# A change to a kernel

A Trainium2 kernel in Tile for eight cores. Each change is traced through the code before it is run; then its result is given, and at the end why.

## The inputs

From the reference program:

~~~python
D_MODEL = 1024
BATCH = 1
SEQ = 2048
DEPTH = 1
HEAD_DIM = 64
SB_HEADS = 8
SB_WIDTH = SB_HEADS * HEAD_DIM
DIFF_HEADS = 4
DIFF_QK_WIDTH = DIFF_HEADS * 2 * HEAD_DIM
DIFF_V_DIM = 2 * HEAD_DIM
DIFF_WIDTH = DIFF_HEADS * DIFF_V_DIM
BLOCK_Q = 128
NORM_EPS = 1e-6
SPLIT_SIZES = (SB_WIDTH, SB_WIDTH, SB_WIDTH, SB_WIDTH,
               DIFF_QK_WIDTH, DIFF_QK_WIDTH, DIFF_WIDTH, DIFF_WIDTH,
               D_MODEL, D_MODEL)
IN_COLS = sum(SPLIT_SIZES)
kernel_name = "stickbreak_diffattn_gated_hybrid"
_drawn_inputs = setup_float32
def setup_float32(seed: int = 0) -> dict:
    key = jax.random.key(0)
    ks = jax.random.split(key, 14)
    f32 = jnp.float32
    nrm = lambda k, shape, s: jax.random.normal(k, shape, f32) * s
    return {
        "x": nrm(ks[0], (BATCH, SEQ, D_MODEL), 1.0),
        "pre_norm_g": 1.0 + nrm(ks[1], (DEPTH, D_MODEL), 0.02),
        "w_in": nrm(ks[2], (DEPTH, D_MODEL, IN_COLS), D_MODEL ** -0.5),
        "b_gate": nrm(ks[3], (DEPTH, 2 * D_MODEL), 0.02),
        "lambda_q1": nrm(ks[4], (DEPTH, HEAD_DIM), 0.1),
        "lambda_k1": nrm(ks[5], (DEPTH, HEAD_DIM), 0.1),
        "lambda_q2": nrm(ks[6], (DEPTH, HEAD_DIM), 0.1),
        "lambda_k2": nrm(ks[7], (DEPTH, HEAD_DIM), 0.1),
        "subln_g": 1.0 + nrm(ks[8], (DEPTH, DIFF_V_DIM), 0.02),
        "w_o_sb": nrm(ks[9], (DEPTH, SB_WIDTH, D_MODEL), SB_WIDTH ** -0.5),
        "w_o_diff": nrm(ks[10], (DEPTH, DIFF_WIDTH, D_MODEL), DIFF_WIDTH ** -0.5),
        "w_out": nrm(ks[11], (DEPTH, D_MODEL, D_MODEL), D_MODEL ** -0.5),
        "post_norm_g": 1.0 + nrm(ks[12], (DEPTH, D_MODEL), 0.02),
    }
def setup_float32(seed=0):
    import zlib
    import numpy as np
    out = dict(_drawn_inputs(seed))
    spreads = {}
    factors = {'b_gate': 8.0,
     'lambda_k1': 3.14,
     'lambda_q2': 3.304,
     'subln_g': 4.951,
     'post_norm_g': 4.086}
    for name, (base, spread) in spreads.items():
        noise = np.random.default_rng([zlib.crc32(name.encode()), seed]).standard_normal(out[name].shape)
        drawn = base * np.exp(spread * noise) if base else spread * noise
        out[name] = __import__('jax').numpy.asarray(drawn.astype(out[name].dtype))
    for name, factor in factors.items():
        out[name] = (out[name] * factor).astype(out[name].dtype)
    return out
def setup_inputs():
    return {k: jnp.asarray(v).astype(jnp.bfloat16) for k, v in setup_float32(0).items()}
~~~

## The kernel

This version passes the check below. Parts that the changes do not touch are left out, as marked.

~~~python
import contextlib
from types import SimpleNamespace
import numpy as np
import concourse.bass as bass
from concourse import mybir
from concourse.libnrt import PhysicalAddress
from concourse.replica_groups import get_dma_mask_from_physical, logical_to_physical_core_id
AF = mybir.ActivationFunctionType
ALU = mybir.AluOpType
AX = mybir.AxisListType
BF = mybir.dt.bfloat16
F16 = mybir.dt.float16
F32 = mybir.dt.float32
I32 = mybir.dt.int32
GROUPS = [list(range(8))]
NEG = -30000.0
EPS = 1e-6
SAFE_BITS = int(np.float32(48.0).view(np.int32))
def input_shard_spec():
    return {}
def _const_table():
    i = np.arange(128)
    l, j = i[:, None], i[None, :]
    eye = (l == j).astype(np.float32)
    tri = (l >= j).astype(np.float32)
    shift = (l == j - 1).astype(np.float32) - eye
    carry = ((l == 127) & (j == 0)).astype(np.float32)
    last = np.broadcast_to(l == 127, (128, 128)).astype(np.float32)
    m_sb = (l < j).astype(np.float32)
    m_dt = np.where(l > j, NEG, 0.0)
    m_dr = np.where(j > l, NEG, 0.0)
    return np.concatenate([eye, tri, shift, carry, last, m_sb, m_dt, m_dr], 1).astype(np.float16)
def _aug_table():
    pos = np.arange(2048)
    lo, hi, one, zero = pos % 128, pos // 128 * 128, np.ones(2048), np.zeros(2048)
    per_core = []
    for core in range(8):
        s = 2.0 ** (-2.0 * (core // 2 + 1))
        k = np.stack([one, s * lo, s * hi, one, one])
        q = np.stack([zero, one, one, -s * lo, -s * hi])
        per_core.append(np.concatenate([k, q], 1))
    return np.stack(per_core).astype(np.float16)
def _chunks(blocks):
    pairs = [(b, kb) for b in blocks for kb in range(b, -1, -1)]
    return [pairs[i:i + 4] for i in range(0, len(pairs), 4)]
PIECES = {1: 2, 0: 4}
CH = {1: _chunks(range(8, 16)), 0: _chunks(range(0, 8))}
def kernel(tc, ins, outs):
    nc = tc.nc
    E = mybir.EngineType
    pid = nc.sync.partition_id()
# ... lines 52 to 56 left out
    with es:
        cst = es.enter_context(tc.sbuf_pool(name="cst", bufs=1))
# ... lines 59 to 61 left out
        ct = cst.tile([128, 8, 128], F16, name="ct")
        nc.scalar.dma_start(out=ct[:, 0, :], in_=ctab[:, 0:128])
        eye, tri, shift, carry, last, m_sb, m_dt, m_dr = (ct[:, i, :] for i in range(8))
        pg = cst.tile([128, 8], BF, name="pg")
        nc.scalar.dma_start(out=pg[:], in_=ins["pre_norm_g"][0, :].rearrange("(d p) -> p d", p=128))
        sg = cst.tile([128, 128], BF, name="sg")
        nc.scalar.dma_start(out=sg[:], in_=ins["subln_g"][0:1, :].to_broadcast([128, 128]))
        lamv = cst.tile([128, 4, 64], BF, name="lamv")
        xin = cst.tile([128, 2, 1024], BF, name="xin")
        for h in range(2):
            nc.sync.dma_start(out=xin[:, h, :], in_=x[0, bass.ds(pid * 128 + h * 1024, 128), :])
        wz = [rp.tile([128, 8, 512], BF, name=f"wz{i}") for i in range(2)]
        wg = [cst.tile([128, 2, 8, 512], BF, name=f"wg{i}") for i in range(2)]
        wqk = cst.tile([128, 8, 256], BF, name="wqk")
        wv = cst.tile([128, 8, 128], BF, name="wv")
# ... lines 77 to 81 left out
        kT = cst.tile([128, 2048], F16, name="kT")
        qT = cst.tile([128, 2048], F16, name="qT")
        kS = cst.tile([128, 2048], F16, name="kS")
        qS = cst.tile([128, 2048], F16, name="qS")
        sqt = cst.tile([128, 2, 512], BF, name="sqt")
        own = cst.tile([128, 2, 8, 128], BF, name="own")
        hTs = [cst.tile([128, 8, 8, 128], BF, name=f"hT{h}") for h in range(2)]
        eyeb = cst.tile([128, 128], BF, name="eyeb")
        nc.vector.tensor_copy(eyeb[:], eye)
        epsc = cst.tile([128, 2], F32, name="epsc")
        nc.vector.memset(epsc[:, 0:1], EPS)
        nc.vector.memset(epsc[:, 1:2], 4 * EPS)
        pgf = cst.tile([128, 8], F32, name="pgf")
        zro = cst.tile([128, 8], F32, name="zro")
        nc.vector.memset(zro[:], 0.0)
        bd = cst.tile([128, 2, 128], BF, name="bd")
        vtx = cst.tile([128, 16, 64], BF, name="vtx")
        vrx = cst.tile([128, 16, 64], BF, name="vrx")
        vs = cst.tile([128, 16, 65], F16, name="vs")
        dv = cst.tile([128, 16, 65], F16, name="dv")
        va = cst.tile([128, 16, 129], BF, name="va")
        G = cst.tile([128, 16, 17], F32, name="G")
        gT = cst.tile([128, 16, 256], F16, name="gT")
        zs = cst.tile([128, 2, 512], BF, name="zs")
        zd = cst.tile([128, 2, 4, 128], BF, name="zd")
        lam = cst.tile([128, 4], F32, name="lam")
        bg = cst.tile([128, 16], BF, name="bg")
        bgf = cst.tile([128, 16], F32, name="bgf")
        png = cst.tile([128, 1024], BF, name="png")
        mx = cst.tile([128, 8], F32, name="mx")
        mxb = cst.tile([128, 1], BF, name="mxb")
        with tc.psum_pool(name="pp", bufs=1) as pp:
            ss = cst.tile([128, 2], F32, name="ss")
            rstd = cst.tile([128, 2], F32, name="rstd")
            nc.vector.tensor_copy(pgf[:], pg[:])
            for h in range(2):
                sq = rp.tile([128, 1024], BF, name="sq", bufs=2)
                nc.vector.scalar_tensor_tensor(out=sq[:], in0=xin[:, h, :], scalar=1.0, in1=xin[:, h, :], op0=ALU.mult, op1=ALU.mult, accum_out=ss[:, h:h + 1])
                nc.scalar.activation(rstd[:, h:h + 1], ss[:, h:h + 1], AF.Sqrt, scale=1.0 / 1024, bias=epsc[:, 0:1])
                nc.vector.reciprocal(rstd[:, h:h + 1], rstd[:, h:h + 1])
                hn = rp.tile([128, 1024], BF, name="hn", bufs=2)
                nc.vector.tensor_scalar(out=hn[:], in0=xin[:, h, :], scalar1=rstd[:, h:h + 1], scalar2=None, op0=ALU.mult)
                tp = pp.tile([128, 8, 128], BF, name="tp", tag="pj", bufs=4)
                for d in range(8):
                    nc.tensor.transpose(tp[:, d, :], hn[:, d * 128:(d + 1) * 128], eyeb[:])
                nc.vector.tensor_tensor(out=own[:, h, 0:4], in0=tp[:, 0:4], in1=pg[:, 0:4].unsqueeze(2).to_broadcast([128, 4, 128]), op=ALU.mult)
                for d in range(4, 8):
                    nc.scalar.activation(own[:, h, d], tp[:, d], AF.Copy, scale=pgf[:, d:d + 1])
            with tc.collective(replica_groups=GROUPS, shared_outs=[t[:] for t in hTs], sems=4) as cc:
                parts = [(h, slice(d, d + 4)) for h in range(2) for d in (0, 4)]
                incs = [cc.remote_dma_broadcast_einops(hTs[h][:, :, ds], own[:, h, ds], remote_sem=sem, repeat="R p d f -> S p R d f") for (h, ds), sem in zip(parts, cc.sems)]
                for (h, ds), sem, inc in zip(parts, cc.sems, incs):
                    cc.wait_inc(sem, inc, acquire=[hTs[h][:, :, ds]])
            nc.vector.tensor_copy(wv[0:1, 0, 0:1], own[0:1, 1, 0, 0:1])
            nc.sync.dma_start(out=wv[:, :, 0:64], in_=w_r[:, :, bass.ds(pid * 64 + 1024, 64)])
# ... lines 137 to 142 left out
            for i, n in enumerate(("lambda_q1", "lambda_k1", "lambda_q2", "lambda_k2")):
                nc.sync.dma_start(out=lamv[:, i, :], in_=ins[n][0:1, :].to_broadcast([128, 64]))
            nc.sync.dma_start(out=png[:], in_=ins["post_norm_g"][0:1, :].to_broadcast([128, 1024]))
            nc.gpsimd.memset(va[:, :, 128:129], 1.0)
            nc.gpsimd.memset(G[:], 1.0)
            nc.gpsimd.memset(vs[:, :, 64:65], 0.0)
            nc.gpsimd.tensor_copy(dv[:, :, 64:65], ct[:, 0, 0:1].unsqueeze(1).to_broadcast([128, 16, 1]))
            nc.gpsimd.memset(bd[:], 0.0)
            nc.gpsimd.memset(bd[0:64, 0, 0:64], 8.0)
            nc.gpsimd.memset(bd[64:128, 0, 64:128], 0.125)
            nc.gpsimd.memset(bd[:, 1, :], 1.0 / 128)
            def zproj(h, i):
                zp = pp.tile([128, 512], F32, name="zp", tag="pj", bufs=4)
                for d in range(8):
                    nc.tensor.matmul(zp[:], lhsT=own[:, h, d, :], rhs=wz[i][:, d, :], start=d == 0, stop=d == 7)
                th = wk.tile([128, 512], F32, name="th", bufs=1)
                nc.scalar.activation(th[:], zp[:], AF.Tanh, scale=0.5)
                if i == 0:
                    nc.vector.scalar_tensor_tensor(out=zs[:, h], in0=th[:], scalar=1.0, in1=zp[:], op0=ALU.add, op1=ALU.mult)
                else:
                    nc.vector.scalar_tensor_tensor(out=th[:], in0=th[:], scalar=1.0, in1=zp[:], op0=ALU.add, op1=ALU.mult)
                    nc.vector.scalar_tensor_tensor(out=zd[:, h], in0=th[:].rearrange("p (a b) -> p a b", a=4), scalar=0.4, in1=sg[:].unsqueeze(1).to_broadcast([128, 4, 128]), op0=ALU.mult, op1=ALU.mult)
            for i in range(2):
                for h in range(2):
                    zproj(h, i)
            rowp.__exit__(None, None, None)
            spp = es.enter_context(tc.sbuf_pool(name="spp", bufs=1, reuse_waits="tile"))
            sps = {h: spp.tile([128, sum(len(c) for c in CH[h]) * 128], F16, name=f"sp{h}") for h in range(2)}
            def proj(t):
                hT, s0 = hTs[t // 2], 4 * (t % 2)
                sl = slice(t * 512, t * 512 + 512)
                pss = {}
                def mm(m, ds):
                    if m not in pss:
                        pss[m] = pp.tile([128, 4, 128], F32, name="ps", tag="pj", bufs=4)
                    ps = pss[m]
                    for d in ds:
                        nc.tensor.matmul(ps[:], lhsT=wqk[:, d, m * 128:m * 128 + 128], rhs=hT[:, s0:s0 + 4, d, :], start=d == 0, stop=d == 7)
                def qk(m, dst, dstS, ds=range(8)):
                    mm(m, ds)
                    psf = pss[m][:].rearrange("p a b -> p (a b)")
                    sc = 0.125 if m == 0 else 1.0
                    nc.vector.tensor_scalar(out=dst[0:64, sl], in0=psf[0:64], scalar1=sc, scalar2=None, op0=ALU.mult)
                    nc.scalar.activation(dstS[64:128, sl], psf[64:128], AF.Copy, scale=sc)
                    if t < 2:
                        nc.scalar.activation(dstS[0:64, sl], psf[64:128], AF.Copy, scale=sc)
                    else:
                        nc.vector.tensor_scalar(out=dstS[0:64, sl], in0=psf[64:128], scalar1=sc, scalar2=None, op0=ALU.mult)
                    r0 = 64 * m
                    nc.vector.tensor_tensor(out=sqt[r0:r0 + 64, t % 2, :], in0=dst[0:64, sl], in1=dst[0:64, sl], op=ALU.mult)
                def v():
                    pv = pp.tile([128, 4, 128], F32, name="pv", tag="pj", bufs=4)
                    for i in range(4):
                        for d in range(8):
                            nc.tensor.matmul(pv[:, i, :], lhsT=hT[:, s0 + i, d, :], rhs=wv[:, d, :], start=d == 0, stop=d == 7)
                    b = slice(4 * t, 4 * t + 4)
                    nc.vector.tensor_scalar(out=vs[:, b, 0:64], in0=pv[:, :, 0:64], scalar1=0.5, scalar2=None, op0=ALU.mult)
                    nc.vector.tensor_copy(vtx[:, b, :], pv[:, :, 64:128])
                def diff():
                    pd = pp.tile([128, 4, 64], F32, name="pd", tag="pj", bufs=4)
                    for i in range(4):
                        b = 4 * t + i
                        nc.tensor.matmul(pd[:, i, :], lhsT=shift, rhs=vs[:, b, 0:64], start=True, stop=b == 0)
                        if b:
                            nc.tensor.matmul(pd[:, i, :], lhsT=carry, rhs=vs[:, b - 1, 0:64], start=False, stop=True)
                    nc.vector.tensor_copy(dv[:, 4 * t:4 * t + 4, 0:64], pd[:])
                def bound():
                    sqs = sqt[:, t % 2, :]
                    pb = pp.tile([128, 512], F32, name="pb", tag="pj", bufs=4)
                    nc.tensor.matmul(pb[:], lhsT=bd[:, 0, :], rhs=sqs, start=True, stop=True)
                    nc.vector.reduce_max(mx[:, t:t + 1], pb[:], axis=AX.X)
                return [lambda **a: qk(0, qT, qS, **a), lambda **a: qk(1, kT, kS, **a), v, diff, bound, mm]
            def zbatch(cs):
                zz = [pp.tile([128, 4, 128], F32, name="z", tag="z", bufs=4) for _ in cs]
                for c in range(0, len(cs), 2):
                    for i in range(4):
                        for r, (h, ch), z in zip((0, 64), cs[c:c + 2], zz[c:c + 2]):
                            if i < len(CH[h][ch]):
                                b, kb = CH[h][ch][i]
                                nc.tensor.matmul(z[:, i, :], lhsT=kS[r:r + 64, kb * 128:kb * 128 + 128], rhs=qS[r:r + 64, b * 128:b * 128 + 128], start=True, stop=True)
                for (h, ch), z in zip(cs, zz):
                    pairs = CH[h][ch]
                    n = len(pairs)
                    nc.scalar.activation(sps[h][:, ch * 512:ch * 512 + n * 128].rearrange("p (a b) -> p a b", b=128), z[:, 0:n, :], AF.Softplus)
                    for i, (b, kb) in enumerate(pairs):
                        if b == kb:
                            blk = sps[h][:, ch * 512 + i * 128:ch * 512 + i * 128 + 128]
                            nc.gpsimd.tensor_tensor(out=blk, in0=blk, in1=m_sb, op=ALU.mult)
# ... lines 231 to 233 left out
            rcv = [{lo: cst.tile([128, 8, w], F16, name=f"rcv{h}{lo}") for lo, w in ((0, 64), (64, 128))} for h in range(2)]
# ... lines 235 to 240 left out
            nc.gpsimd.tensor_scalar(out=bgf[:], in0=bg[:], scalar1=0.5, scalar2=None, op0=ALU.mult)
            def weave(a, b):
                o, j = [], 0
                for i, f in enumerate(a):
                    o.append(f)
                    while j * len(a) < (i + 1) * len(b):
                        o.append(b[j])
                        j += 1
                return o
            (q0, k0, v0, d0, b0, m0), (q1, k1, v1, d1, b1, m1), (q2, k2, v2, d2, b2, _), (q3, k3, v3, d3, b3, _) = pr
            gps = []
            def early_gate(c):
                gp = pp.tile([128, 2, 128], F32, name="gpe", tag="pj", bufs=4)
                for d in range(8):
                    nc.tensor.matmul(gp[:], lhsT=wg[0][:, 0, d, c * 128:c * 128 + 128], rhs=own[:, :, d, :], start=d == 0, stop=d == 7)
                gps.append(gp)
            order = [lambda m=m, i=i: m(i, range(4)) for m in (m0, m1) for i in range(2)]
            order += [lambda f=f: f(ds=range(4, 8)) for f in (q0, k0, q1, k1)]
            order += weave([q2, k2, v0, d0, b0], zb[:2]) + weave([q3, k3, v1, d1, b1], zb[2:5])
            order += weave([v3, v2, b3, d3, d2, b2, lambda: early_gate(0), lambda: early_gate(1)], zb[5:])
            with tc.manual_schedule(engines={E.PE, E.Activation, E.DVE}):
                for f in order:
                    f()
                nc.vector.reduce_max(mx[:, 4:5], mx[:, 0:4], axis=AX.X)
                nc.vector.tensor_copy(mxb[:], mx[:, 4:5])
                pf = pp.tile([128, 1], F32, name="pf", tag="pj", bufs=4)
                nc.tensor.matmul(pf[:], lhsT=bd[:, 1, :], rhs=mxb[:], start=True, stop=True)
                nc.vector.tensor_copy(mx[:, 5:6], pf[:])
                for c, gp in enumerate(gps):
                    nc.scalar.activation(gT[:, c, :].rearrange("p (a b) -> p a b", a=2), gp[:], AF.Tanh, scale=0.5, bias=bgf[:, c:c + 1])
            wo = hTs[0][:].rearrange("p a b c -> p (a b c)").rearrange("p (m k d) -> p m k d", m=2, k=4)
            wout = hTs[1][:].rearrange("p a b c -> p (a b c)").rearrange("p (k d) -> p k d", k=8)
            nc.sync.dma_start(out=wo[:, 0], in_=ins["w_o_sb"][0].rearrange("(k p) d -> p k d", p=128))
            nc.sync.dma_start(out=wo[:, 1], in_=ins["w_o_diff"][0].rearrange("(k p) d -> p k d", p=128))
            nc.sync.dma_start(out=wout[:], in_=ins["w_out"][0].rearrange("(k p) d -> p k d", p=128))
            lp = wk.tile([128, 2, 64], F32, name="lp", bufs=1)
            nc.gpsimd.tensor_tensor(out=lp[:, 0, :], in0=lamv[:, 0, :], in1=lamv[:, 1, :], op=ALU.mult)
            nc.gpsimd.tensor_tensor(out=lp[:, 1, :], in0=lamv[:, 2, :], in1=lamv[:, 3, :], op=ALU.mult)
            for arm in tc.SwitchCoreId([E.Pool], n=128):
                rank, base = arm.logical % 8, arm.logical - arm.logical % 8
                me, peer = (logical_to_physical_core_id(base + r, arm.node_id_4) for r in (rank, rank ^ 1))
                dst = PhysicalAddress.from_phys(peer, node_id=arm.node_id_4)
                cc1.remote_dma(vrx[:], vtx[:], remote_sem=cc1.sems[2], pid=dst.pnc, routing_id=dst.rid, dma_engine_mask=get_dma_mask_from_physical(me, peer))
                cc1.wait_inc(cc1.sems[2], bin(get_dma_mask_from_physical(peer, me)).count("1"), acquire=[vrx[:]])
            nc.gpsimd.tensor_copy(va[:, :, 0:64], vtx[:])
            nc.gpsimd.tensor_copy(va[:, :, 64:128], vrx[:])
            risk = nc.values_load(mx[0:1, 5:6].bitcast(I32), min_val=0, max_val=2 ** 31 - 1)
            with tc.If(risk > SAFE_BITS):
                nm = spp.tile([128, 65], F16, name="nm")
                nc.vector.memset(nm[:], 0.0)
                mrow = spp.tile([128, 4], F32, name="mrow")
                for b in range(16):
                    nk = (b + 1) * 128
                    cs = list(range(0, nk, 512))
                    for c in cs:
                        n = min(512, nk - c)
                        ms = pp.tile([128, 512], F32, name="ms", tag="pj", bufs=4)
                        nc.tensor.matmul(ms[:, 0:n], lhsT=qT[0:69, b * 128:b * 128 + 128], rhs=kT[0:69, c:c + n], start=True, stop=c != cs[-1])
                        if c == cs[-1]:
                            nc.tensor.matmul(ms[:, n - 128:n], lhsT=eye, rhs=m_dr, start=False, stop=True)
                        nc.vector.reduce_max(mrow[:, c // 512:c // 512 + 1], ms[:, 0:n], axis=AX.X)
                    nc.vector.reduce_max(nm[:, 64:65], mrow[:, 0:len(cs)], axis=AX.X)
                    pm = pp.tile([128, 128], F32, name="pm", tag="pj", bufs=4)
                    nc.tensor.matmul(pm[0:65, :], lhsT=nm[:], rhs=eye, start=True, stop=True)
                    nc.vector.tensor_scalar(out=qT[64:65, b * 128:b * 128 + 128], in0=pm[64:65, :], scalar1=-1.0, scalar2=None, op0=ALU.mult)
        with tc.psum_pool(name="pe", bufs=1, reuse_waits="tile") as pe:
            snd = [{lo: src[:, lo * 8:lo * 8 + 8 * w].rearrange("p (a b) -> p a b", a=8) for lo, w in ((0, 64), (64, 128))} for src in (kS, qS)]
            accs = {}
            ads = {}
            def gate(c):
                t = {}
                def mm():
                    t[0] = pe.tile([128, 2, 128], F32, name="gp", tag="uf", bufs=2)
                    for d in range(8):
                        nc.tensor.matmul(t[0][:], lhsT=wg[c // 8][:, (c // 4) % 2, d, (c % 4) * 128:(c % 4) * 128 + 128], rhs=own[:, :, d, :], start=d == 0, stop=d == 7)
                def evac():
                    nc.scalar.activation(gT[:, c, :].rearrange("p (a b) -> p a b", a=2), t[0][:], AF.Tanh, scale=0.5, bias=bgf[:, c:c + 1])
                return mm, evac
            def sb_job(h, c):
# ... lines 320 to 322 left out
                def fill():
                    C = pe.tile([128, 4, 128], F32, name="C", tag="b", bufs=4)
                    nc.tensor.matmul(C[:, 0:n, :], lhsT=tri, rhs=sps[h][:, c * 512:c * 512 + n * 128], start=True, stop=True)
                    d["C"] = C
                def act():
                    P = wk.tile([128, 4, 128], F16, name="P", bufs=4)
                    nc.scalar.activation(P[:, 0:n, :], d["C"][:, 0:n, :], AF.Exp, scale=-1.0)
                    d["P"] = P
                def av():
                    for lo in range(0, n, 4):
                        part(lo, min(n, lo + 4))
                def part(lo, hi):
                    U = pe.tile([128, 4, 128], F32, name="U", tag="uf", bufs=2)
# ... lines 336 to 341 left out
                    while i < hi:
# ... lines 343 to 345 left out
                        Tm = wk.tile([128, 4, 64], F32, name="Tm", bufs=6)
# ... lines 347 to 363 left out
            def df_job(h, c):
# ... lines 365 to 367 left out
                def fill():
                    S = pe.tile([128, 4, 128], F32, name="S", tag="b", bufs=4)
                    for i, (b, kb) in enumerate(pairs):
                        nc.tensor.matmul(S[:, i, :], lhsT=kT[0:69, kb * 128:kb * 128 + 128], rhs=qT[0:69, b * 128:b * 128 + 128], start=True, stop=b != kb)
                        if b == kb:
                            nc.tensor.matmul(S[:, i, :], lhsT=eye, rhs=m_dt, start=False, stop=True)
                    d["S"] = S
                def act():
                    p = wk.tile([128, 4, 128], BF, name="p", bufs=4)
                    nc.scalar.activation(p[:, 0:n, :], d["S"][:, 0:n, :], AF.Exp)
                    d["p"] = p
                def av():
                    for i, (b, kb) in enumerate(pairs):
                        if b == kb:
                            ads[b] = pe.tile([128, 129], F32, name="ad", tag="ad", bufs=2)
                        ad = ads[b][:]
                        nc.tensor.matmul(ad, lhsT=d["p"][:, i, :], rhs=va[:, kb, :], start=b == kb, stop=kb == 0)
                        if kb == 0:
                            rl = wk.tile([128, 1], F32, name="rl", bufs=4)
                            nc.vector.reciprocal(rl[:], ad[:, 128:129])
                            nc.vector.tensor_scalar(out=snd[h][64][:, b % 8, :], in0=ad[:, 0:128], scalar1=rl[:], scalar2=None, op0=ALU.mult)
                return fill, act, av
            def exchange(cc, h):
                los = (0, 64)
                incs = [cc.remote_dma_broadcast_einops(rcv[h][lo][:], snd[h][lo], remote_sem=cc.sems[i], rearrange="R p S f -> S p R f") for i, lo in enumerate(los)]
                for i, lo in enumerate(los):
                    cc.wait_inc(cc.sems[i], incs[i], acquire=[rcv[h][lo][:]])
            al = [wg[h][:].rearrange("p a b c -> p (a b c)").rearrange("p (r d) -> p r d", r=8) for h in range(2)]
            def gather(cc, sems, h, fin):
                n = 1024 // PIECES[h]
                pieces = [slice(c, c + n) for c in range(0, 1024, n)]
                for arm in tc.SwitchCoreId([E.Pool], n=128):
                    rank, base = arm.logical % 8, arm.logical - arm.logical % 8
                    ph = [logical_to_physical_core_id(base + r, arm.node_id_4) for r in range(8)]
                    if rank:
                        dst = PhysicalAddress.from_phys(ph[0], node_id=arm.node_id_4)
                        m = get_dma_mask_from_physical(ph[rank], ph[0])
                        for cs, sem in zip(pieces, sems):
                            cc.remote_dma(al[h][:, rank, cs], fin[:, cs], remote_sem=sem, pid=dst.pnc, routing_id=dst.rid, dma_engine_mask=m)
                    else:
                        cc.wait_entry_barrier(synchronizes=[al[h]])
                        tot = sum(bin(get_dma_mask_from_physical(ph[r], ph[0])).count("1") for r in range(1, 8))
                        for cs, sem in zip(pieces, sems):
                            nc.gpsimd.tensor_copy(al[h][:, 0, cs], fin[:, cs])
                            cc.wait_inc(sem, tot, acquire=[al[h][:, 1:8, cs]])
                for cs in pieces:
                    nc.sync.dma_start(out=out[0, h * 1024:h * 1024 + 1024, cs].rearrange("(r p) d -> p r d", p=128), in_=al[h][:, :, cs])
            def final(h):
# ... lines 416 to 418 left out
                def pre_sb():
                    osb = wk.tile([128, 8, 64], BF, name="osb")
                    nc.vector.tensor_tensor(out=osb[:], in0=rcv[h][0][:], in1=zs[:, h].rearrange("p (a b) -> p a b", a=8), op=ALU.mult)
                    d[0] = osb[:].rearrange("p a b -> p (a b)")
                def pre_df(newton):
                    pair = rcv[h][64][:].rearrange("p (a m) f -> p a m f", m=2)
                    dd = spp.tile([128, 4, 128], F32, name="dd", bufs=1)
                    dz = wk.tile([128, 512], F32, name="th", bufs=1)[:].rearrange("p (a b) -> p a b", a=4)
                    s4 = wk.tile([128, 2, 4], F32, name="s4")
                    r4 = wk.tile([128, 4], F32, name="r4")
                    odf = wk.tile([128, 4, 128], BF, name="odf")
                    d[1] = odf[:].rearrange("p a b -> p (a b)")
                    def sub(c):
                        nc.vector.scalar_tensor_tensor(out=dd[:, :, c:c + 64], in0=pair[:, :, 1, 64 - c:128 - c], scalar=lam[:, 3:4], in1=pair[:, :, 0, c:c + 64], op0=ALU.mult, op1=ALU.add)
                    def sqr(a):
                        d2 = wk.tile([128, 128], F32, name="d2", bufs=2)
                        if newton or a < 2:
                            nc.vector.scalar_tensor_tensor(out=d2[:], in0=dd[:, a], scalar=1.0, in1=dd[:, a], op0=ALU.mult, op1=ALU.mult, accum_out=s4[:, 0, a:a + 1])
                        else:
                            nc.scalar.activation(d2[:], dd[:, a], AF.Square, accum_out=s4[:, 0, a:a + 1])
                    def times_z():
                        nc.vector.tensor_tensor(out=dz, in0=dd[:], in1=zd[:, h], op=ALU.mult)
                    def scale():
                        nc.vector.tensor_tensor(out=odf[:], in0=dz, in1=r4[:].unsqueeze(2).to_broadcast([128, 4, 128]), op=ALU.mult)
                    if not newton:
                        def root():
                            nc.scalar.activation(s4[:, 1], s4[:, 0], AF.Sqrt, scale=1.0 / 128, bias=epsc[:, 0:1])
                            nc.vector.reciprocal(r4[:], s4[:, 1])
                        return [lambda: sub(0), lambda: sub(64), lambda: sqr(2), lambda: sqr(3), lambda: sqr(0), lambda: sqr(1), times_z, root, scale]
                    v, y = s4[:, 1], r4[:]
                    t = wk.tile([128, 4], F32, name="nt")
                    steps = [lambda: nc.vector.tensor_scalar(out=v, in0=s4[:, 0], scalar1=1.0 / 128, scalar2=EPS, op0=ALU.mult, op1=ALU.add),
                             lambda: nc.vector.tensor_scalar(out=y.bitcast(I32), in0=v.bitcast(I32), scalar1=-0.5, scalar2=float(0x5f3759df), op0=ALU.mult, op1=ALU.add)]
                    for _ in range(2):
                        steps += [lambda: nc.vector.tensor_tensor(out=t[:], in0=y, in1=y, op=ALU.mult),
                                  lambda: nc.vector.scalar_tensor_tensor(out=t[:], in0=t[:], scalar=-0.5, in1=v, op0=ALU.mult, op1=ALU.mult),
                                  lambda: nc.vector.scalar_tensor_tensor(out=y, in0=t[:], scalar=1.5, in1=y, op0=ALU.add, op1=ALU.mult)]
                    return [lambda: sub(0), lambda: sub(64)] + [lambda a=a: sqr(a) for a in range(4)] + [steps[0], times_z] + steps[1:] + [scale]
                def tr(m):
                    tp = pe.tile([128, 4, 128], BF, name="tp2", tag="uf", bufs=2)
                    for a in range(4):
                        nc.tensor.transpose(tp[:, a, :], d[m][:, a * 128:a * 128 + 128], eyeb[:])
                    oT[m] = wk.tile([128, 4, 128], BF, name="oT", bufs=3)
                    nc.vector.tensor_copy(oT[m][:], tp[:])
                def y(m, q):
                    if q == 0:
                        ys[m] = spp.tile([128, 8, 128], BF, name="yg", bufs=2)
                    yp = pe.tile([128, 4, 128], F32, name="y", tag="uf", bufs=2)
                    for i in range(4):
                        dcol = (4 * q + i) * 128
                        for a in range(4):
                            nc.tensor.matmul(yp[:, i, :], lhsT=wo[:, m, a, dcol:dcol + 128], rhs=oT[m][:, a, :], start=a == 0, stop=a == 3)
                    c0 = 8 * m + 4 * q
                    nc.vector.scalar_tensor_tensor(out=ys[m][:, 4 * q:4 * q + 4], in0=gT[:, c0:c0 + 4, h * 128:h * 128 + 128], scalar=1.0, in1=yp[:], op0=ALU.add, op1=ALU.mult)
                def merge(q):
                    q4 = slice(4 * q, 4 * q + 4)
                    nc.vector.tensor_tensor(out=ys[0][:, q4], in0=ys[0][:, q4], in1=ys[1][:, q4], op=ALU.add)
                ssq = wk.tile([128, 4], F32, name="ssq")
                fo = sps[1][:, h * 2048:h * 2048 + 2048].bitcast(F32)
                def po(c):
                    p = pe.tile([128, 512], F32, name="po", tag="b", bufs=4)
                    for k in range(8):
                        nc.tensor.matmul(p[:], lhsT=ys[0][:, k, :], rhs=wout[:, k, c * 512:c * 512 + 512], start=k == 0, stop=k == 7)
                    sqo = spp.tile([128, 512], BF, name="sqo")
                    nc.scalar.activation(sqo[:], p[:], AF.Square, accum_out=ssq[:, c:c + 1])
                    if c == 0:
                        nc.vector.tensor_scalar(out=ssq[:, 2:3], in0=ssq[:, 0:1], scalar1=1.0 / 1024, scalar2=4 * EPS, op0=ALU.mult, op1=ALU.add)
                    cs = slice(c * 512, c * 512 + 512)
                    nc.vector.tensor_tensor(out=fo[:, cs], in0=p[:], in1=png[:, cs], op=ALU.mult)
                def rst():
                    nc.scalar.activation(ssq[:, 2:3], ssq[:, 1:2], AF.Sqrt, scale=1.0 / 1024, bias=ssq[:, 2:3])
                    nc.vector.reciprocal(ssq[:, 3:4], ssq[:, 2:3])
                def scale_out():
                    n = 1024 // PIECES[h]
                    fc = spp.tile([128, 1024], BF, name="fin", bufs=2)
                    for c in range(0, 1024, n):
                        cs = slice(c, c + n)
                        nc.vector.scalar_tensor_tensor(out=fc[:, cs], in0=fo[:, cs], scalar=ssq[:, 3:4], in1=xin[:, h, cs], op0=ALU.mult, op1=ALU.add)
                    return fc
                return SimpleNamespace(pre_sb=pre_sb, pre_df=pre_df, tr=tr, y=y, merge=merge, po=po, rst=rst, scale_out=scale_out)
            def units(h, lead):
                sb = [sb_job(h, c) for c in range(len(CH[h]))]
                df = [df_job(h, c) for c in range(len(CH[h]))]
                o = []
                for i in range(len(sb) + lead):
                    if i < len(sb):
                        o.append(sb[i])
                    if i >= lead:
                        o.append(df[i - lead])
                return o
            def run(jobs, extra):
                for j in jobs[:3]:
                    j[0]()
                for i, (f, a, v) in enumerate(jobs):
                    if i + 3 < len(jobs):
                        jobs[i + 3][0]()
                    a()
                    for g in extra.get(i, ()):
                        g()
                    v()
            fs = {h: final(h) for h in range(2)}
            f, g = fs[1], fs[0]
            with tc.manual_schedule(engines={E.PE, E.Activation, E.DVE}):
                def gates(ids, step):
                    fill = {}
                    for n, i in enumerate(ids):
                        mm, evac = gate(i)
                        fill.setdefault(step * n, []).append(mm)
                        fill.setdefault(step * n + 1, []).append(evac)
                    return fill
                run(units(1, 1), gates(range(2, 13), 4))
                exchange(cc1, 1)
                block.__exit__(None, None, None)
                for i in range(2):
                    nc.vector.reduce_sum(lam[:, i:i + 1], lp[:, i, :], axis=AX.X)
                nc.scalar.activation(lam[:, 0:2], lam[:, 0:2], AF.Exp)
                nc.vector.tensor_tensor(out=lam[:, 2:3], in0=lam[:, 1:2], in1=lam[:, 0:1], op=ALU.subtract)
                nc.vector.tensor_scalar(out=lam[:, 3:4], in0=lam[:, 2:3], scalar1=-0.2, scalar2=None, op0=ALU.add)
                fill = gates(range(13, 16), 2)
                for i, w in {7: [f.pre_sb, lambda: f.tr(0)], 9: [lambda: f.y(0, 0)], 12: [lambda: f.y(0, 1)]}.items():
                    fill.setdefault(i, []).extend(w)
                steps = f.pre_df(True)
                for i in range(len(steps)):
                    fill.setdefault(8 + i * 9 // len(steps), []).append(steps[i])
                run(units(0, 2), fill)
            with tc.manual_schedule(engines={E.PE, E.Activation, E.DVE, E.Pool}):
                with tc.collective(replica_groups=GROUPS, shared_outs=[rcv[0][lo][:] for lo in (0, 64)] + al, sems=8) as cc:
                    exchange(cc, 0)
                    f.tr(1)
                    for q in range(2):
                        f.y(1, q)
                        f.merge(q)
                    g.pre_sb()
                    for w in g.pre_df(False):
                        w()
                    f.po(0)
                    f.po(1)
                    g.tr(0)
                    g.tr(1)
                    f.rst()
                    g.y(0, 0)
                    gather(cc, cc.sems[2:4], 1, f.scale_out())
                    g.y(0, 1)
                    for q in range(2):
                        g.y(1, q)
                        g.merge(q)
                    g.po(0)
                    g.po(1)
                    g.rst()
                    gather(cc, cc.sems[4:8], 0, g.scale_out())
~~~

## The check

Each version is built for the chip and then run in the instruction-level simulator with its race detector on. The run must end, and the outputs must be finite and agree with the reference within bounds. A version can fail by a data race, a semaphore race, a deadlock, NaN or inf, wrong values, a read of memory that it has not written, or a refusal by the build. The simulator fills memory that was never written with NaN and refuses most reads of bytes that still belong to an earlier tile. Tile gives a tile its slot at its first write; tiles of one tag take their slots in the order in which the code first writes them, while other ready work may be reordered; a deadlock over slots is found when the kernel is built.

## Change 1, to the kernel above

~~~diff
--- before.py
+++ after.py
@@ -1,4 +1,5 @@
 import contextlib
+import itertools
 from types import SimpleNamespace
 import numpy as np
 import concourse.bass as bass
@@ -110,7 +111,10 @@
         png = cst.tile([128, 1024], BF, name="png")
         mx = cst.tile([128, 8], F32, name="mx")
         mxb = cst.tile([128, 1], BF, name="mxb")
-        with tc.psum_pool(name="pp", bufs=1) as pp:
+        ssl = cst.tile([128, 1], F32, name="ssl")
+        with tc.psum_pool(name="pp", bufs=1, reuse_waits="tile") as pp:
+            turn = itertools.cycle(("uf", "ad"))
+            pj = lambda: next(turn)
             ss = cst.tile([128, 2], F32, name="ss")
             rstd = cst.tile([128, 2], F32, name="rstd")
             nc.vector.tensor_copy(pgf[:], pg[:])
@@ -121,7 +125,7 @@
                 nc.vector.reciprocal(rstd[:, h:h + 1], rstd[:, h:h + 1])
                 hn = rp.tile([128, 1024], BF, name="hn", bufs=2)
                 nc.vector.tensor_scalar(out=hn[:], in0=xin[:, h, :], scalar1=rstd[:, h:h + 1], scalar2=None, op0=ALU.mult)
-                tp = pp.tile([128, 8, 128], BF, name="tp", tag="pj", bufs=4)
+                tp = pp.tile([128, 8, 128], BF, name="tp", tag=pj(), bufs=2)
                 for d in range(8):
                     nc.tensor.transpose(tp[:, d, :], hn[:, d * 128:(d + 1) * 128], eyeb[:])
                 nc.vector.tensor_tensor(out=own[:, h, 0:4], in0=tp[:, 0:4], in1=pg[:, 0:4].unsqueeze(2).to_broadcast([128, 4, 128]), op=ALU.mult)
@@ -152,7 +156,7 @@
             nc.gpsimd.memset(bd[64:128, 0, 64:128], 0.125)
             nc.gpsimd.memset(bd[:, 1, :], 1.0 / 128)
             def zproj(h, i):
-                zp = pp.tile([128, 512], F32, name="zp", tag="pj", bufs=4)
+                zp = pp.tile([128, 512], F32, name="zp", tag=pj(), bufs=2)
                 for d in range(8):
                     nc.tensor.matmul(zp[:], lhsT=own[:, h, d, :], rhs=wz[i][:, d, :], start=d == 0, stop=d == 7)
                 th = wk.tile([128, 512], F32, name="th", bufs=1)
@@ -174,7 +178,7 @@
                 pss = {}
                 def mm(m, ds):
                     if m not in pss:
-                        pss[m] = pp.tile([128, 4, 128], F32, name="ps", tag="pj", bufs=4)
+                        pss[m] = pp.tile([128, 4, 128], F32, name="ps", tag=pj(), bufs=2)
                     ps = pss[m]
                     for d in ds:
                         nc.tensor.matmul(ps[:], lhsT=wqk[:, d, m * 128:m * 128 + 128], rhs=hT[:, s0:s0 + 4, d, :], start=d == 0, stop=d == 7)
@@ -183,15 +187,15 @@
                     psf = pss[m][:].rearrange("p a b -> p (a b)")
                     sc = 0.125 if m == 0 else 1.0
                     nc.vector.tensor_scalar(out=dst[0:64, sl], in0=psf[0:64], scalar1=sc, scalar2=None, op0=ALU.mult)
-                    nc.scalar.activation(dstS[64:128, sl], psf[64:128], AF.Copy, scale=sc)
-                    if t < 2:
-                        nc.scalar.activation(dstS[0:64, sl], psf[64:128], AF.Copy, scale=sc)
-                    else:
-                        nc.vector.tensor_scalar(out=dstS[0:64, sl], in0=psf[64:128], scalar1=sc, scalar2=None, op0=ALU.mult)
+                    for r in (64, 0):
+                        if t < 2:
+                            nc.scalar.activation(dstS[r:r + 64, sl], psf[64:128], AF.Copy, scale=sc)
+                        else:
+                            nc.vector.tensor_scalar(out=dstS[r:r + 64, sl], in0=psf[64:128], scalar1=sc, scalar2=None, op0=ALU.mult)
                     r0 = 64 * m
                     nc.vector.tensor_tensor(out=sqt[r0:r0 + 64, t % 2, :], in0=dst[0:64, sl], in1=dst[0:64, sl], op=ALU.mult)
                 def v():
-                    pv = pp.tile([128, 4, 128], F32, name="pv", tag="pj", bufs=4)
+                    pv = pp.tile([128, 4, 128], F32, name="pv", tag=pj(), bufs=2)
                     for i in range(4):
                         for d in range(8):
                             nc.tensor.matmul(pv[:, i, :], lhsT=hT[:, s0 + i, d, :], rhs=wv[:, d, :], start=d == 0, stop=d == 7)
@@ -199,7 +203,7 @@
                     nc.vector.tensor_scalar(out=vs[:, b, 0:64], in0=pv[:, :, 0:64], scalar1=0.5, scalar2=None, op0=ALU.mult)
                     nc.vector.tensor_copy(vtx[:, b, :], pv[:, :, 64:128])
                 def diff():
-                    pd = pp.tile([128, 4, 64], F32, name="pd", tag="pj", bufs=4)
+                    pd = pp.tile([128, 4, 64], F32, name="pd", tag=pj(), bufs=2)
                     for i in range(4):
                         b = 4 * t + i
                         nc.tensor.matmul(pd[:, i, :], lhsT=shift, rhs=vs[:, b, 0:64], start=True, stop=b == 0)
@@ -208,12 +212,12 @@
                     nc.vector.tensor_copy(dv[:, 4 * t:4 * t + 4, 0:64], pd[:])
                 def bound():
                     sqs = sqt[:, t % 2, :]
-                    pb = pp.tile([128, 512], F32, name="pb", tag="pj", bufs=4)
+                    pb = pp.tile([128, 512], F32, name="pb", tag=pj(), bufs=2)
                     nc.tensor.matmul(pb[:], lhsT=bd[:, 0, :], rhs=sqs, start=True, stop=True)
                     nc.vector.reduce_max(mx[:, t:t + 1], pb[:], axis=AX.X)
                 return [lambda **a: qk(0, qT, qS, **a), lambda **a: qk(1, kT, kS, **a), v, diff, bound, mm]
             def zbatch(cs):
-                zz = [pp.tile([128, 4, 128], F32, name="z", tag="z", bufs=4) for _ in cs]
+                zz = [pp.tile([128, 4, 128], F32, name="z", tag="b", bufs=4) for _ in cs]
                 for c in range(0, len(cs), 2):
                     for i in range(4):
                         for r, (h, ch), z in zip((0, 64), cs[c:c + 2], zz[c:c + 2]):
@@ -250,24 +254,23 @@
             (q0, k0, v0, d0, b0, m0), (q1, k1, v1, d1, b1, m1), (q2, k2, v2, d2, b2, _), (q3, k3, v3, d3, b3, _) = pr
             gps = []
             def early_gate(c):
-                gp = pp.tile([128, 2, 128], F32, name="gpe", tag="pj", bufs=4)
+                gp = pp.tile([128, 2, 128], F32, name="gpe", tag="ad", bufs=2)
                 for d in range(8):
                     nc.tensor.matmul(gp[:], lhsT=wg[0][:, 0, d, c * 128:c * 128 + 128], rhs=own[:, :, d, :], start=d == 0, stop=d == 7)
                 gps.append(gp)
             order = [lambda m=m, i=i: m(i, range(4)) for m in (m0, m1) for i in range(2)]
             order += [lambda f=f: f(ds=range(4, 8)) for f in (q0, k0, q1, k1)]
-            order += weave([q2, k2, v0, d0, b0], zb[:2]) + weave([q3, k3, v1, d1, b1], zb[2:5])
-            order += weave([v3, v2, b3, d3, d2, b2, lambda: early_gate(0), lambda: early_gate(1)], zb[5:])
+            def risk_bound():
+                nc.vector.reduce_max(mx[:, 4:5], mx[:, 0:4], axis=AX.X)
+                nc.vector.tensor_copy(mxb[:], mx[:, 4:5])
+                pf = pp.tile([128, 1], F32, name="pf", tag="uf", bufs=2)
+                nc.tensor.matmul(pf[:], lhsT=bd[:, 1, :], rhs=mxb[:], start=True, stop=True)
+                nc.vector.tensor_copy(mx[:, 5:6], pf[:])
+            order += weave([q2, k2, v0, b0], zb[:2]) + weave([q3, k3, d0, v1, b1], zb[2:4])
+            order += [zb[4], v3, d1, zb[5], v2, b3, b2, zb[6], d3, d2, zb[7], lambda: early_gate(0), zb[8], risk_bound, lambda: early_gate(1)]
             with tc.manual_schedule(engines={E.PE, E.Activation, E.DVE}):
                 for f in order:
                     f()
-                nc.vector.reduce_max(mx[:, 4:5], mx[:, 0:4], axis=AX.X)
-                nc.vector.tensor_copy(mxb[:], mx[:, 4:5])
-                pf = pp.tile([128, 1], F32, name="pf", tag="pj", bufs=4)
-                nc.tensor.matmul(pf[:], lhsT=bd[:, 1, :], rhs=mxb[:], start=True, stop=True)
-                nc.vector.tensor_copy(mx[:, 5:6], pf[:])
-                for c, gp in enumerate(gps):
-                    nc.scalar.activation(gT[:, c, :].rearrange("p (a b) -> p a b", a=2), gp[:], AF.Tanh, scale=0.5, bias=bgf[:, c:c + 1])
             wo = hTs[0][:].rearrange("p a b c -> p (a b c)").rearrange("p (m k d) -> p m k d", m=2, k=4)
             wout = hTs[1][:].rearrange("p a b c -> p (a b c)").rearrange("p (k d) -> p k d", k=8)
             nc.sync.dma_start(out=wo[:, 0], in_=ins["w_o_sb"][0].rearrange("(k p) d -> p k d", p=128))
@@ -294,16 +297,16 @@
                     cs = list(range(0, nk, 512))
                     for c in cs:
                         n = min(512, nk - c)
-                        ms = pp.tile([128, 512], F32, name="ms", tag="pj", bufs=4)
+                        ms = pp.tile([128, 512], F32, name="ms", tag=pj(), bufs=2)
                         nc.tensor.matmul(ms[:, 0:n], lhsT=qT[0:69, b * 128:b * 128 + 128], rhs=kT[0:69, c:c + n], start=True, stop=c != cs[-1])
                         if c == cs[-1]:
                             nc.tensor.matmul(ms[:, n - 128:n], lhsT=eye, rhs=m_dr, start=False, stop=True)
                         nc.vector.reduce_max(mrow[:, c // 512:c // 512 + 1], ms[:, 0:n], axis=AX.X)
                     nc.vector.reduce_max(nm[:, 64:65], mrow[:, 0:len(cs)], axis=AX.X)
-                    pm = pp.tile([128, 128], F32, name="pm", tag="pj", bufs=4)
+                    pm = pp.tile([128, 128], F32, name="pm", tag=pj(), bufs=2)
                     nc.tensor.matmul(pm[0:65, :], lhsT=nm[:], rhs=eye, start=True, stop=True)
                     nc.vector.tensor_scalar(out=qT[64:65, b * 128:b * 128 + 128], in0=pm[64:65, :], scalar1=-1.0, scalar2=None, op0=ALU.mult)
-        with tc.psum_pool(name="pe", bufs=1, reuse_waits="tile") as pe:
+            pe = pp
             snd = [{lo: src[:, lo * 8:lo * 8 + 8 * w].rearrange("p (a b) -> p a b", a=8) for lo, w in ((0, 64), (64, 128))} for src in (kS, qS)]
             accs = {}
             ads = {}
@@ -392,7 +395,7 @@
                 incs = [cc.remote_dma_broadcast_einops(rcv[h][lo][:], snd[h][lo], remote_sem=cc.sems[i], rearrange="R p S f -> S p R f") for i, lo in enumerate(los)]
                 for i, lo in enumerate(los):
                     cc.wait_inc(cc.sems[i], incs[i], acquire=[rcv[h][lo][:]])
-            al = [wg[h][:].rearrange("p a b c -> p (a b c)").rearrange("p (r d) -> p r d", r=8) for h in range(2)]
+            al = [t.rearrange("p (r d) -> p r d", r=8) for t in (sps[1][:, 4096:12288].bitcast(BF), wg[0][:].rearrange("p a b c -> p (a b c)"))]
             def gather(cc, sems, h, fin):
                 n = 1024 // PIECES[h]
                 pieces = [slice(c, c + n) for c in range(0, 1024, n)]
@@ -421,6 +424,7 @@
                     nc.vector.tensor_tensor(out=osb[:], in0=rcv[h][0][:], in1=zs[:, h].rearrange("p (a b) -> p a b", a=8), op=ALU.mult)
                     d[0] = osb[:].rearrange("p a b -> p (a b)")
                 def pre_df(newton):
+                    eng = nc.gpsimd if newton else nc.vector
                     pair = rcv[h][64][:].rearrange("p (a m) f -> p a m f", m=2)
                     dd = spp.tile([128, 4, 128], F32, name="dd", bufs=1)
                     dz = wk.tile([128, 512], F32, name="th", bufs=1)[:].rearrange("p (a b) -> p a b", a=4)
@@ -437,9 +441,9 @@
                         else:
                             nc.scalar.activation(d2[:], dd[:, a], AF.Square, accum_out=s4[:, 0, a:a + 1])
                     def times_z():
-                        nc.vector.tensor_tensor(out=dz, in0=dd[:], in1=zd[:, h], op=ALU.mult)
+                        eng.tensor_tensor(out=dz, in0=dd[:], in1=zd[:, h], op=ALU.mult)
                     def scale():
-                        nc.vector.tensor_tensor(out=odf[:], in0=dz, in1=r4[:].unsqueeze(2).to_broadcast([128, 4, 128]), op=ALU.mult)
+                        eng.tensor_tensor(out=odf[:], in0=dz, in1=r4[:].unsqueeze(2).to_broadcast([128, 4, 128]), op=ALU.mult)
                     if not newton:
                         def root():
                             nc.scalar.activation(s4[:, 1], s4[:, 0], AF.Sqrt, scale=1.0 / 128, bias=epsc[:, 0:1])
@@ -526,7 +530,10 @@
                         fill.setdefault(step * n, []).append(mm)
                         fill.setdefault(step * n + 1, []).append(evac)
                     return fill
-                run(units(1, 1), gates(range(2, 13), 4))
+                fill = gates(range(2, 13), 4)
+                for c, gp in enumerate(gps):
+                    fill.setdefault(c, []).insert(0, lambda c=c, gp=gp: nc.scalar.activation(gT[:, c, :].rearrange("p (a b) -> p a b", a=2), gp[:], AF.Tanh, scale=0.5, bias=bgf[:, c:c + 1]))
+                run(units(1, 1), fill)
                 exchange(cc1, 1)
                 block.__exit__(None, None, None)
                 for i in range(2):
@@ -534,7 +541,7 @@
                 nc.scalar.activation(lam[:, 0:2], lam[:, 0:2], AF.Exp)
                 nc.vector.tensor_tensor(out=lam[:, 2:3], in0=lam[:, 1:2], in1=lam[:, 0:1], op=ALU.subtract)
                 nc.vector.tensor_scalar(out=lam[:, 3:4], in0=lam[:, 2:3], scalar1=-0.2, scalar2=None, op0=ALU.add)
-                fill = gates(range(13, 16), 2)
+                fill = {}
                 for i, w in {7: [f.pre_sb, lambda: f.tr(0)], 9: [lambda: f.y(0, 0)], 12: [lambda: f.y(0, 1)]}.items():
                     fill.setdefault(i, []).extend(w)
                 steps = f.pre_df(True)
@@ -544,24 +551,30 @@
             with tc.manual_schedule(engines={E.PE, E.Activation, E.DVE, E.Pool}):
                 with tc.collective(replica_groups=GROUPS, shared_outs=[rcv[0][lo][:] for lo in (0, 64)] + al, sems=8) as cc:
                     exchange(cc, 0)
+                    late = [gate(i) for i in range(13, 16)]
                     f.tr(1)
-                    for q in range(2):
-                        f.y(1, q)
-                        f.merge(q)
+                    f.y(1, 0)
+                    for mm, evac in late:
+                        mm()
+                        evac()
+                    nc.scalar.activation(ssl[:], epsc[:, 0:1], AF.Sqrt)
+                    f.merge(0)
+                    f.y(1, 1)
+                    f.merge(1)
                     g.pre_sb()
                     for w in g.pre_df(False):
                         w()
                     f.po(0)
                     f.po(1)
                     g.tr(0)
+                    g.y(0, 0)
                     g.tr(1)
+                    g.y(0, 1)
                     f.rst()
-                    g.y(0, 0)
-                    gather(cc, cc.sems[2:4], 1, f.scale_out())
-                    g.y(0, 1)
                     for q in range(2):
                         g.y(1, q)
                         g.merge(q)
+                    gather(cc, cc.sems[2:4], 1, f.scale_out())
                     g.po(0)
                     g.po(1)
                     g.rst()
~~~

### Trace

1. Hunks in order.
 - `itertools` is imported; `ssl` [128,1] F32 is new.
 - `pp` gains `reuse_waits="tile"`; `pj()` alternates tags "uf" and "ad", two slots each.
 - `tp`, `zp`, `ps`, `pv`, `pd`, `pb` move from "pj" to `pj()`; `z` moves to "b", four slots.
 - `qk`: both `dstS` halves go to ACT for t<2 and to DVE otherwise.
 - `gpe` is fixed on "ad" and `pf` on "uf"; `order` is rewritten; the two early Tanh evacuations leave the first manual block.
 - `ms` and `pm` inside `tc.If` take `pj()`.
 - `pe = pp` replaces the second PSUM pool.
 - `al[0]` becomes `sps[1][:, 4096:12288]`; `al[1]` becomes `wg[0]`.
 - `pre_df(True)` runs `times_z` and `scale` on Pool.
 - The early Tanh goes to fill entries 0 and 1 of `run(units(1, 1))`; gates 13 to 15 become `late`; the tail is reordered.

2. PSUM space: "uf" 2 + "ad" 2 + "b" 4 = 8 banks. `tp` is 8*128*2 = 2048 bytes, and `ps`, `zp`, `z`, `C`, `S` are 512 fp32 = 2048 bytes, one bank each. The eight banks of the Trainium skill's PSUM page are exactly filled.

3. First trips of `pj()`: `tp` takes uf, ad; the four `zp` take uf, ad, uf, ad. The four `ps` tiles of `m0`, `m1` take uf, ad, uf, ad and stay open together, filling two and two. `q0,k0,q1,k1` find them in `pss` and evacuate them. Then q2 uf, k2 ad, v0 uf, b0 ad, q3 uf, k3 ad, d0 uf, v1 ad, b1 uf, v3 ad, d1 uf, v2 ad, b3 uf, b2 ad, d3 uf, d2 ad. Each is evacuated in its own function, so no slot stays held up to here.

4. Does the new order read `vs` too early? `d1` needs blocks 3 to 7, from v0 and v1, both earlier. `d3` needs v3 and block 11 of v2, both earlier; `d2` needs v2 and v1. Closed. `weave` puts zb[0] after q2, zb[1] after v0, zb[2] after q3 and zb[3] after d0; zb[4] follows b1. None comes earlier relative to q or k than before. Chunks are 25 + 9 = 34; batches of four would make nine, fitting indices 0 to 8, though the line that builds `zb` is left out.

5. `qk`: DVE reads PSUM partitions 64:128 and writes SBUF at 64 or 0, fp16, one tensor input. This is legal, and every `dstS` half is still written.

6. Who holds "ad" after `order`? `early_gate(0)` writes gpe0 after d2 is evacuated; `early_gate(1)` writes gpe1. Both "ad" slots now belong to gpe tiles. Their only reader is the Tanh, now in `fill.setdefault(c, []).insert(0, ...)` of `run(units(1, 1), fill)`, after the `tc.If` in the code. `pf` takes "uf" and is released by the copy into `mx[:, 5:6]`.

7. Inside `tc.If(risk > SAFE_BITS)`: b=0 writes one `ms` and one `pm`, with consecutive `pj()` turns, so one is "uf" and one "ad". A middle trip, b=7 (nk=1024), makes two `ms` and one `pm`; b=15 makes four and one. The first "ad" tile in the block needs gpe0's slot. Slots of one tag are given in code order: gpe0, gpe1, then this one. That slot frees only when Tanh 0 has read gpe0. The If's contents are scheduled as one unit that outside instructions cannot enter, so the Tanh cannot be put between its matmuls. That the branch might be false at run time does not matter, since slots are given at build.

8. Could Tanh 0 go before the If? On ACT, the second manual block orders exp of job 0, Tanh 0, exp of job 1, Tanh 1. Exp 0 needs C of sb job 0 from PE, which reads `tri` and `sps[1]`, not `qT`; C takes a "b" slot, not "ad". So no data edge pins the Tanh behind the If. PE's third fill, df job 0, does read `qT[0:69]` written in the If, but it comes after C 0 and C 1. An escape therefore exists only if the scheduler hoists fills, exps and Tanhs from a later manual block over a branch earlier in code. If the If is placed where the code has it, the wait is circular: If waits for an "ad" slot, the slot waits for Tanh, Tanh comes after the If. The earlier version evacuated `gps` before the If and had no such wait.

9. After the If, `ads[b]` first takes "ad" at job index 2, after Tanh 0 and Tanh 1 at indices 0 and 1; that part closes.

10. `al` regions: `sps[1]` has 100*128 = 12800 columns; 4096:12288 is 8192 two-byte elements = 8*1024, in bounds. `fo` uses 0:4096, disjoint. `sps[1]` is last read by `fill` of h=1 jobs, before the collective naming `al` in `shared_outs`. `wg[0]` is read by gates 0 to 7, all issued before it; late gates 13 to 15 read `wg[1]`, which is no longer in `al`. Closed.

11. Late gates: `y(1, 0)` reads gT 8:12, all evacuated by `gates(range(2, 13), 4)`; `y(1, 1)` reads 12:16, and 13 to 15 are evacuated just before. Tags rotate: tp2, y, gp, gp, gp, y, each released by a copy, Tanh or `scalar_tensor_tensor` already issued. `ssl` is written from `epsc` and not read.

12. Pool work in `pre_df(True)`: `dd`, `zd`, `dz`, `r4`, `odf` are all SBUF, so the Trainium skill's bar on GpSimd touching PSUM is not met. DVE writes `r4` before Pool reads it; Tile tracks both. `dz` shares tag "th" with one slot; the second user comes after `scale` in code order. Closed.

13. Tail: `g.y(0, 0)` takes a `yg` slot after `f.po(1)` last reads `ys[0]`; g's `ys[1]` comes after `f.merge(1)`. `oT` with three slots reuses f's `oT[0]`, read out by then. The gather for h=1 comes later but keeps `cc.sems[2:4]`, and `fo` of h=1 is not overwritten. Closed.

14. Weighing: the space, the aliases, the engines and the tail close. What remains is the slot cycle of steps 6 to 8: both "ad" banks are held across an If that itself asks for "ad" banks, with the releases behind it. It depends on the scheduler not hoisting work over the branch, so it is probable rather than certain. The forecast is a deadlock over slots found at build.

Verdict before the run: it deadlocks (chance of passing: 38 in 100).

### Result

The version passed the check.

## Why change 1 passed

A near version failed with a data race:

~~~text
concourse.bass_interp.WorkerRaceCondition: Worker process crashed during simulation: 1 (exit code 1)
Worker 1 raised bass_rust.RaceCondition: Multi-core race on wg1_120: prior op issued by core 0, current op issued by core 7 (detected on core 0)
WRITE(wg1_120) without proper synchronization with prior op READ(wg1_120) which is core 0 PE instruction #2105, but this WRITE is only synchronized with core 0 PE instructions through #2052.
Prior Instruction I-5251 :  PE Ldweights in=[dt.bfloat16@wg1_120_set+7296:[[8192, 128], [1, 128]]] tile_size=(128, 128) tile_position=(0, 0)  layer=timed_kernel
[cut]
~~~

From that version to this one:

~~~diff
--- before.py
+++ after.py
@@ -396,5 +396,5 @@
                 for i, lo in enumerate(los):
                     cc.wait_inc(cc.sems[i], incs[i], acquire=[rcv[h][lo][:]])
-            al = [wg[h][:].rearrange("p a b c -> p (a b c)").rearrange("p (r d) -> p r d", r=8) for h in range(2)]
+            al = [t.rearrange("p (r d) -> p r d", r=8) for t in (sps[1][:, 4096:12288].bitcast(BF), wg[0][:].rearrange("p a b c -> p (a b c)"))]
             def gather(cc, sems, h, fin):
                 n = 1024 // PIECES[h]
~~~

The easiest break is core 0's `wg[1]`. The `late` gates 13 to 15 now run their matmuls inside the last collective and read `wg[c // 8]`, which is `wg[1]`. In the near version `al[1]` was also `wg[1]`, so `gather(cc, cc.sems[2:4], 1, ...)` made the peers write there.

The message fits. Offset 7296 is 4096 + 6*512 + 128, so half 1, d = 6, column 128: gate 13. Core 7 writes `al[1][:, 7, cs]`, elements 7168 to 8191, which covers it. Its write was ordered only with PE through #2052, and the Ldweights is #2105. The rule, from the message, is that a remote write must be ordered after the receiver's last read. Declaring the buffer in `shared_outs` likely covers only reads before the collective; no printed line orders the late ones.

The new `al` line makes the targets `wg[0]` for h = 1 and `sps[1][:, 4096:12288]` for h = 0. Gates 0 to 7 read `wg[0]` and the h = 1 fills read `sps[1]`, all coded before that collective. `fo` stays in columns 0 to 4095. The earlier kernel could use `wg[1]` because `gates(range(13, 16), 2)` stood before the collective.

On a chip. No chip run of this version is shown, and a pass in the simulator leaves that open.

The trace in hindsight. Step 14 went wrong. Step 7 said "the Tanh cannot be put between its matmuls", which is true but does not matter; it only has to run before the If. Step 8 found that "no data edge pins the Tanh behind the If", and step 14 still chose code order for it.

The check's statement that other ready work may be reordered should have decided it. As far as the printed lines show, both early Tanhs need only exp 0 and exp 1, whose `C` tiles use tag "b" and read `tri` and `sps[1]`; the first `qT` reader, df job 0, comes third on PE. So both "ad" slots can free before the If. The pass shows no cycle was found; that this order was used is likely, not printed.

Step 10 closed the real risk correctly, naming `wg[1]` as "no longer in `al`", but did not show that core 7's range would have met gate 13. The trace named no fault besides the slot cycle.

To carry over. When reads of a buffer move inside a collective that lists the same buffer in `shared_outs`, check that peers' writes are ordered after those reads or land in another buffer. Before calling a slot cycle across an If, follow the releasing instruction's dependencies to see whether it can be scheduled first.
